# A change to a kernel

A Trainium2 kernel in Tile. Each change is traced through the code before it is run; then its result is given, and at the end why.

## The inputs

From the reference program:

~~~python
D_MODEL = 1024
BATCH = 1
SEQ = 4096
DEPTH = 1
DEC_BATCH = 8
DEC_SEQ = 8
PAST_LEN = 4096
PAGE_SIZE = 128
HEAD_DIM = 64
ATTN_HEADS = D_MODEL // 128
KV_HEADS = max(1, ATTN_HEADS // 4)
Q_PER_KV = ATTN_HEADS // KV_HEADS
ATTN_DIM = ATTN_HEADS * HEAD_DIM
KV_DIM = KV_HEADS * HEAD_DIM
WINDOW = 128
ATTN_BLOCK = WINDOW
MEM_HEADS = 4
MEM_DIM = MEM_HEADS * HEAD_DIM
N_MEM = 256
CONV_DIM = D_MODEL - ATTN_DIM - MEM_DIM
CONV_W = 3
CONV_BUF = CONV_W - 1
MIX_DIM = CONV_DIM + ATTN_DIM + MEM_DIM
IN_DIM = 4 * CONV_DIM + 2 * ATTN_DIM + 2 * KV_DIM + 2 * MEM_DIM
RMS_EPS = 1e-6
kernel_name = "hymba_conv_swa_sink_memxattn_step"
_drawn_inputs = setup_inputs
def setup_inputs(seed: int = 0) -> dict:
    key = jax.random.key(seed)
    ks = jax.random.split(key, 20)
    f32 = jnp.float32
    nrm = lambda k, shp, sc: jax.random.normal(k, shp, f32) * sc
    return {
        "x_prompt": nrm(ks[0], (BATCH, SEQ, D_MODEL), 1.0),
        "x_sample": nrm(ks[1], (DEC_BATCH, DEC_SEQ, D_MODEL), 1.0),
        "mem_prompt": nrm(ks[2], (BATCH, N_MEM, D_MODEL), 1.0),
        "cache_win_k": nrm(ks[3], (DEPTH, DEC_BATCH, WINDOW, KV_HEADS, HEAD_DIM), 1.0),
        "cache_win_v": nrm(ks[4], (DEPTH, DEC_BATCH, WINDOW, KV_HEADS, HEAD_DIM), 1.0),
        "state_conv": nrm(ks[5], (DEPTH, DEC_BATCH, CONV_BUF, CONV_DIM), 1.0),
        "cache_mem_k": nrm(ks[6], (DEPTH, DEC_BATCH, N_MEM, MEM_HEADS, HEAD_DIM), 1.0),
        "cache_mem_v": nrm(ks[7], (DEPTH, DEC_BATCH, N_MEM, MEM_HEADS, HEAD_DIM), 1.0),
        "norm_pre": 1.0 + nrm(ks[8], (DEPTH, D_MODEL), 0.05),
        "norm_post": 1.0 + nrm(ks[9], (DEPTH, D_MODEL), 0.05),
        "norm_mem": 1.0 + nrm(ks[10], (DEPTH, D_MODEL), 0.05),
        "w_in": nrm(ks[11], (DEPTH, D_MODEL, IN_DIM), D_MODEL ** -0.5),
        "conv_w": nrm(ks[12], (DEPTH, CONV_W, CONV_DIM), CONV_W ** -0.5),
        "attn_sinks": nrm(ks[13], (DEPTH, ATTN_HEADS), 0.5),
        "w_mem_kv": nrm(ks[14], (DEPTH, D_MODEL, 2 * MEM_DIM), D_MODEL ** -0.5),
        "w_out": nrm(ks[15], (DEPTH, MIX_DIM, D_MODEL), MIX_DIM ** -0.5),
    }
def setup_inputs(seed=0):
    import zlib
    import numpy as np
    out = dict(_drawn_inputs(seed))
    spreads = {}
    factors = {'attn_sinks': 8.0}
    for name, (base, spread) in spreads.items():
        noise = np.random.default_rng([zlib.crc32(name.encode()), seed]).standard_normal(out[name].shape)
        drawn = base * np.exp(spread * noise) if base else spread * noise
        out[name] = jnp.asarray(drawn.astype(out[name].dtype))
    for name, factor in factors.items():
        out[name] = (out[name] * factor).astype(out[name].dtype)
    return out
~~~

## The kernel

This version passes the check below. Parts that the changes do not touch are left out, as marked.

~~~python
from contextlib import ExitStack
import concourse.bass as bass
import concourse.tile as tile
from concourse import mybir
from concourse.masks import make_identity
from concourse._compat import with_exitstack
F32 = mybir.dt.float32
F32R = mybir.dt.float32r
U8 = mybir.dt.uint8
AF = mybir.ActivationFunctionType
ALU = mybir.AluOpType
AX = mybir.AxisListType
P = 128
D = 1024
KT = D // P
# ... lines 16 to 18 left out
NB = 8
NT = 4096 + NS
HW = 260
XR = 320
NBLK = NT // (2 * HW)
CT = 256
NCH = 4096 // CT
EPS = 1e-6
SCALE = 0.125
NEG = -3.0e38
PRODUCTS = (("A11", "B11"), ("A12", "B21"), ("S2", "T2"), ("S3", "T3"), ("S1", "T1"), ("S4", "B22"), ("A22", "T4"))
NP_ = len(PRODUCTS)
PHASES = (((8, 9), (14, 15), (16, 17), (12, 13)), ((0, 1), (2, 3), (4, 5), (6, 7)), ((10, 11), (18, 19), (20, 21)))
PLAIN_BLOCKS = 2
# ... lines 33 to 35 left out
def hybrid_layer(ctx: ExitStack, tc: tile.TileContext, a: dict):
    nc = tc.nc
    TE, V, S, G, DMA = nc.tensor, nc.vector, nc.scalar, nc.gpsimd, nc.sync
    const = ctx.enter_context(tc.tile_pool(name="const", bufs=1))
    tiny = ctx.enter_context(tc.tile_pool(name="tiny", bufs=3))
    gpre = const.tile([P, KT], F32, name="gpre")
    S.dma_start(gpre, a["gpre"])
    ident = const.tile([P, P], F32, name="ident")
# ... lines 44 to 57 left out
    wa = ctx.enter_context(tc.tile_pool(name="wa", bufs=3 * NP_))
# ... lines 59 to 69 left out
    def z_pool(where, name, w=2):
        return where.enter_context(tc.tile_pool(name=name, bufs=1))
    def open_phase(ph):
# ... lines 73 to 82 left out
        else:
            tp = [own.enter_context(tc.tile_pool(name=f"t2{n}", bufs=3)) for n in "ab"]
            z = [z_pool(own, n) for n in ("z8", "z9", "y0", "y1", "z10", "y2")]
            zp[2], zp[1] = [z[0], z[1], z[4]], [z[2], z[3], z[5]]
        if ph < 2:
            tp = own.enter_context(tc.tile_pool(name=f"t{ph}", bufs=(7, 9)[ph]))
# ... lines 89 to 110 left out
    late = []
    def flush():
        for fn in late:
# ... lines 114 to 121 left out
    def temp(name, which=None):
        if isinstance(tp, list):
            third["turn"] = 1 - third.get("turn", 0)
            return tp[third["turn"] if which is None else which].tile([P, 2 * HW], F32, tag="t", name=name)
# ... lines 126 to 130 left out
    def w_split(w, raw):
        copy = S.copy(w[:, 0], raw)
# ... lines 133 to 253 left out
        in_turn(V.tensor_tensor(x, x, rb.unsqueeze(1).to_broadcast([P, KH, HW]), op=ALU.mult))
# ... lines 255 to 269 left out
    def split(src, name):
        hi = hp.tile([P, KH, XR], F32R, tag="hi", name=f"hi{name}")[:, :, :HW]
        lo = hp.tile([P, KH, XR], F32R, tag="lo", name=f"lo{name}")[:, :, :HW]
        S.copy(hi, src)
        V.tensor_tensor(lo, src, f(hi), op=ALU.subtract)
        return hi, lo
    def product(w, h, bank, first=True, last=True):
# ... lines 277 to 314 left out
        V.tensor_tensor(lo, z, f(hi), op=ALU.subtract)
# ... lines 316 to 326 left out
        S.activation(th, z, AF.Tanh, scale=0.5)
        V.scalar_tensor_tensor(th, th, 1.0, z, op0=ALU.add, op1=ALU.mult)
# ... lines 329 to 337 left out
        S.activation(th, zg, AF.Tanh, scale=0.5)
        V.scalar_tensor_tensor(zg, th, 1.0, zg, op0=ALU.add, op1=ALU.mult)
# ... lines 340 to 344 left out
        V.scalar_tensor_tensor(zg, zb, 0.5, zg, op0=ALU.mult, op1=ALU.mult)
# ... lines 346 to 397 left out
    xs = {}
    steps = [(ph, b, p) for ph in range(3) for b in range(0 if ph else PLAIN_BLOCKS, NBLK) for p in range(NP_)]
# ... lines 400 to 430 left out
    def next_block(ph, b, p):
        nph, nb = (ph, b + 1) if b + 1 < NBLK else (ph + 1, 0)
# ... lines 433 to 534 left out
        for nb, o in {(0, 1): [(0, "B12")], (0, 2): [(0, "B22")], (0, 3): [(1, "B11")], (0, 4): [(1, "B21")],
                      (0, 6): [(1, "B12")], (0, 7): [(1, "B22")], (1, 2): [(2, "B11")], (1, 3): [(2, "B21")],
                      (1, 4): [(2, "B12")], (1, 5): [(2, "B22")]}.get((b, s), ()):
# ... lines 538 to 540 left out
        banks, zz[b] = {}, [[None, None], [None, None]]
# ... lines 542 to 564 left out
    S.mul(tiny.tile([P, 8], F32, tag="mx", name="table"), mhalf, 1.0)
# ... lines 566 to 568 left out
    for _ in range(9):
# ... lines 570 to 587 left out
    third = {}
    def third_start():
        keep = right.enter_context(tc.tile_pool(name="memkv", bufs=1, side="right"))
        third["mk"] = keep.tile([P, 2, 4, 256], F32R, name="mk")
        third["mkv"] = keep.tile([P, 2, 512], F32, name="mkv")
# ... lines 593 to 602 left out
        third["pre"] = right.enter_context(tc.tile_pool(name="pre", bufs=1, side="right"))
# ... lines 604 to 612 left out
        third[k] = xm, wm
# ... lines 614 to 619 left out
        tc.keep_in_program_order(S.activation(t, t, AF.Square, accum_out=mss[:, i : i + 1]))
# ... lines 621 to 624 left out
    def mem_product(k):
# ... lines 626 to 628 left out
        xs, wl = (third["parts"][:, 2 * (k % 3) + i].bitcast(F32R) for i in range(2))
        xs = xs.rearrange("p (a n) -> p a n", a=2)
# ... lines 631 to 635 left out
        V.tensor_tensor(wl, wm, f(wh), op=ALU.subtract)
        third["sum"] = k, xs, wh, wl
    def mem_sum():
        if "sum" not in third:
            return
        k, xs, wh, wl = third.pop("sum")
# ... lines 642 to 651 left out
    def mem_keys():
        mk, mkv = third["mk"], third["mkv"]
# ... lines 654 to 657 left out
        for hh in range(2):
# ... lines 659 to 664 left out
    def third_jobs(b, p):
        n = NP_ * (b - 1) + p
        jobs = []
        at = {4 * k // 3: k for k in range(KT)}
# ... lines 669 to 689 left out
    def first_chunk():
        mem_stack.close()
        third["work"] = mem_stack.enter_context(tc.tile_pool(name="work", bufs=5, side="right"))
# ... lines 693 to 722 left out
    wo, wo_raw = [[None, None] for _ in range(KT)], {}
# ... lines 724 to 730 left out
            wo_raw[j] = third["work"].tile([P, 512], F32, tag="u", name=f"wor{j}")
        DMA.dma_start(wo_raw[j], a["w_out"][k][:, 512 * h : 512 * h + 512])
    def wo_split(j):
        h, k = divmod(j, KT)
        wo[k][h] = wa.tile([P, 2, 512], F32R, tag="w", name=f"wo{k}_{h}")
# ... lines 736 to 749 left out
    def input_projection():
        for i, (ph, b, p) in enumerate(steps):
# ... lines 752 to 820 left out
            if p >= 5:
                ends = finish(ph, b, zz[b], p - 5)
                now = 2 if ph == 0 and b < NBLK - 1 else 1 if ph == 1 and b == 0 else len(ends)
# ... lines 824 to 829 left out
    chunks = {}
    def open_attention():
# ... lines 832 to 839 left out
        yp = ctx.enter_context(tc.tile_pool(name="yp", bufs=2, side="right"))
        bq = att.enter_context(tc.tile_pool(name="bq", bufs=1))
        places = {tag: att.enter_context(tc.tile_pool(name=tag, bufs=1 if tag == "yn" else 2))
                  for tag in ("sm", "p", "yn", "pt", "pv")}
        keys = att.enter_context(tc.tile_pool(name="keys", bufs=1))
        places["xpt"] = att.enter_context(tc.tile_pool(name="xpt", bufs=2))
        bp = {"k": keys, "vT": att.enter_context(tc.tile_pool(name="vT", bufs=1)), "q": bq}
        mixp = att.enter_context(tc.tile_pool(name="mixp", bufs=1))
        late = att.enter_context(tc.tile_pool(name="late", bufs=1))
# ... lines 849 to 855 left out
    def psum(tag, name):
        if ps is None:
# ... lines 858 to 860 left out
        return two_banks("x" if tag == "t" else "w", name)[:, 0]
    def two_banks(tag, name):
        return ps[tag].tile([P, 2, 512], F32, tag=tag, name=name)
    def work(shape, tag, name):
        if ps is None:
            return third["work"].tile(shape, F32, tag="u", name=name)
        return places[tag].tile(shape, F32, tag=tag, name=name)
    def both_values(o, left, right):
        n = len(left)
        for i in range(n):
            for half, steps in enumerate((left, right)):
                v, p = steps[i]
                cs = slice(64 * half, 64 * half + 64)
                TE.matmul(o[cs], v[:, cs], p, start=i == 0, stop=i == n - 1, tile_position=(0, 64 * half))
    left = [lambda queued: None]
    def finish_block(queued=False):
        fn, left[0] = left[0], lambda queued: None
        fn(queued)
    class Chunk:
        def __init__(self, c):
            self.c, self.rds = c, {}
            self.t0 = NS + CT * c
            self.ts = slice(self.t0, self.t0 + CT)
        def pool(self, tag):
            return third["pre"] if self.c == 0 or self.c % 2 else bp[tag]
        def load_keys(self):
            c, t0 = self.c, self.t0
            self.kst = self.pool("k").tile([P, 4, P + CT], F32R, tag="k", name=f"kst{c}")
# ... lines 889 to 891 left out
            for kvh in range(2):
                for half in range(2):
                    G.dma_start(self.kst[half * 64 : half * 64 + 64, 2 * kvh : 2 * kvh + 2, lo:],
                                  qd[:, 0, kvh * 64 : kvh * 64 + 64, t0 - P + lo : t0 + CT].rearrange("a p n -> p a n"))
            self.vT = self.pool("vT").tile([P, CT], F32, tag="vT", name=f"vT{c}")
            DMA.dma_start(self.vT, vd[:, self.ts])
        def load_queries(self):
            self.q = self.pool("q").tile([P, 12, CT], F32R, tag="q", name=f"q{self.c}")
            heads = lambda part, j, ts: qd[part, j : j + 2, :, ts].rearrange("j (v d) n -> d j v n", v=2)
            for part in range(2):
                for n, (i, j) in enumerate(((0, 1), (4, 3), (8, 5))):
                    half = (n == 2) ^ part
                    G.dma_start(self.q[64 * half : 64 * half + 64, i : i + 4, :].rearrange("p (j v) n -> p j v n", v=2),
                                heads(part, j, self.ts))
        def load_mix(self):
            if self.c % 3 == 0:
                self.mix = place.rearrange("p a k n -> p (a k n)")[:, : KT * CT].rearrange("p (k n) -> p k n", k=KT)
            else:
                self.mix = (yp if self.c % 3 == 2 else mixp).tile([P, KT, CT], F32, tag="mix", name=f"mix{self.c}", bufs=1)
            DMA.dma_start(self.mix, md[:, :, self.ts].rearrange("k p n -> p k n"))
        def values(self, vt_prev):
            c = self.c
            self.vts = [vt_prev]
            for i in range(2):
                if c == 0:
                    vt = third["vt"] if i else third["work"].tile([P, P], F32, tag="v", name="vt0_0", bufs=1)
                else:
                    vt = vp.tile([P, P], F32, tag="v", name=f"vt{c}_{i}")
                self.vts.append(vt)
                if c == 0:
                    self.value(i, psum("t", f"vtp{c}_{i}")[:, 0:P])
        def value(self, i, t):
            TE.transpose(t, self.vT[:, i * P : i * P + P], ident)
            S.mul(self.vts[1 + i], t, 0.5)
        def pairs(self):
            w = [self.window_pair(i) for i in range(2)]
            x = [self.cross_pair(i, [both for _, _, both in w]) for i in range(2)]
            if self.c:
                w = [(left, right, lambda: None) for left, right, _ in w]
            return [w[0], x[0], w[1], x[1]]
        def cross_pair(self, j, band_values):
            c, pts = self.c, [[], []]
            def both():
                banks = two_banks("w", f"wo{c}_{j}") if c else None
                o = banks[:, 0, CT:] if c else psum("pv", f"xo{c}_{j}")[:, :CT]
                both_values(o, *([(third["mkv"][:, kt, 256 + j * P : 256 + (j + 1) * P], pts[hh][kt]) for kt in range(2)]
                                 for hh in range(2)))
                if c:
                    band_values[j](banks[:, :, :CT])
# ... lines 941 to 959 stand in the diff
        def cross_unit(self, h, pts):
            c, nb = self.c, CT // P
            q = self.q[:, h]
            s = psum("s", f"xs{c}_{h}").rearrange("p (b k) -> p b k", b=nb)
# ... lines 964 to 970 stand in the diff
            pt = work([P, 2, CT], "xpt", f"xpt{c}_{h}")
            tt = two_banks("x", f"xt{c}_{h}") if c else None
            for kt in range(2):
                t = tt[:, kt] if c else psum("t", f"xt{c}_{h}_{kt}")
                for i in range(nb):
                    TE.transpose(t[:, i * P : (i + 1) * P], p[:, i, kt * P : (kt + 1) * P], ident)
                if c and h == 0:
                    self.value(kt, t[:, CT : CT + P])
                (S.copy if kt else V.tensor_copy)(pt[:, kt], t[:, :CT])
                pts.append(pt[:, kt])
        def window_pair(self, i):
            steps = [[], []]
            def both_halves(o):
                self.band_values(i, steps, o)
            def both():
                o = psum("pv", f"wo{self.c}_{i}")
                both_values(o, *steps)
                gate = self.mix[:, 4:8, i * P : i * P + P]
                V.tensor_tensor(gate, gate, o.rearrange("p (h q) -> p h q", h=4), op=ALU.mult)
            return *(self.window_unit(i, kvh, steps[kvh]) for kvh in range(2)), both if self.c == 0 else both_halves
        def band_values(self, i, steps, o, gated=True):
            o = o.rearrange("p a (h q) -> p a h q", h=4)
            for n in range(2):
                for kvh in range(2):
                    cs = slice(64 * kvh, 64 * kvh + 64)
                    v, p3 = steps[kvh][n]
                    TE.matmul(o[cs, n], v[:, cs], p3[:, :, 64 * n : 64 * n + 64], start=True, stop=False,
                              tile_position=(0, 64 * kvh))
            for n in range(2):
                for kvh in range(2):
                    cs, rs = slice(64 * kvh, 64 * kvh + 64), slice(64 - 64 * n, 128 - 64 * n)
                    v, p3 = steps[kvh][n]
                    TE.matmul(o[cs, 1 - n], v[rs, cs], p3[rs, :, 64 - 64 * n : 128 - 64 * n], start=False, stop=True,
                              tile_position=(64 - 64 * n, 64 * kvh))
            if gated:
                self.band_gate(i, o)
        def band_gate(self, i, o):
            gate = self.mix[:, 4:8, i * P : i * P + P].rearrange("p h (a q) -> p a h q", a=2)
            V.tensor_tensor(gate, gate, o, op=ALU.mult)
        def window_unit(self, i, kvh, steps):
            b = 2 * self.c + i
            first = b == 0
            sm = work([P, 4, P], "sm", f"sm{b}_{kvh}")
            ss = None if self.c == 0 else two_banks("w", f"ws{b}_{kvh}")
            for half in range(2):
                s = psum("s", f"ws{b}_{kvh}_{half}") if self.c == 0 else ss[:, half]
                s3 = s.rearrange("p (h k) -> p h k", h=2)
                for hh in range(2):
                    for part in range(2):
                        TE.matmul(s3[:, hh, :], self.q[:, 4 + 2 * (2 * half + hh) + kvh, i * P : i * P + P],
                                  self.kst[:, 2 * kvh + part, i * P : i * P + 2 * P], start=part == 0, stop=part == 1)
                S.copy(sm[:, 2 * half : 2 * half + 2, :], s3[:, :, P : 2 * P])
                V.copy_predicated(sm[:, 2 * half : 2 * half + 2, :], third["wmask"], third["negs"] if first else s3[:, :, 0:P])
# ... lines 1024 to 1026 left out
            self.window_transposes(b, kvh, sm, psum("t", f"wt{b}_{kvh}"), steps)
        def window_softmax(self, b, kvh, sm):
            self.window_shares(b, kvh, sm, *self.window_exps(b, kvh, sm))
        def window_exps(self, b, kvh, sm):
            mx = tiny.tile([P, 4], F32, tag="mx", name=f"wmx{b}_{kvh}")
            V.tensor_reduce(mx, sm, axis=AX.X, op=ALU.max)
            nm = tiny.tile([P, 4], F32, tag="nm", name=f"wnm{b}_{kvh}")
            V.scalar_tensor_tensor(nm, mx, -SCALE, third["nsink"][:, 4 * kvh : 4 * kvh + 4], op0=ALU.mult, op1=ALU.min)
            es = tiny.tile([P, 4], F32, tag="es", name=f"wes{b}_{kvh}")
            V.tensor_tensor(es, nm, third["sink"][:, 4 * kvh : 4 * kvh + 4], op=ALU.add)
            S.activation(es, es, AF.Exp)
            den = tiny.tile([P, 4], F32, tag="den", name=f"wden{b}_{kvh}")
            for hh in range(4):
                S.activation(sm[:, hh, :], sm[:, hh, :], AF.Exp, bias=nm[:, hh : hh + 1], scale=SCALE,
                             accum_out=den[:, hh : hh + 1])
            return den, es
        def window_shares(self, b, kvh, sm, den, es):
            V.tensor_tensor(den, den, es, op=ALU.add)
            rd = tiny.tile([P, 4], F32, tag="rd", name=f"wrd{b}_{kvh}")
            V.reciprocal(rd, den)
            V.tensor_tensor(sm, sm, rd.unsqueeze(2).to_broadcast([P, 4, P]), op=ALU.mult)
        def window_transposes(self, b, kvh, sm, t, steps):
            for hh in range(4):
                TE.transpose(t[:, hh * P : (hh + 1) * P], sm[:, hh, :], ident)
            self.window_masks(b, kvh, t, steps)
        def window_masks(self, b, kvh, t, steps):
            i, first = b % 2, b == 0
            pt = work([P, 512], "pt", f"wpt{b}_{kvh}")
            S.copy(pt, t)
            p3 = pt.rearrange("p (h q) -> p h q", h=4)
            if not first:
                pv = work([P, 512], "pv", f"wpv{b}_{kvh}")
                G.affine_select(pv.rearrange("p (h q) -> p h q", h=4), p3, pattern=[[0, 4], [-1, P]], compare_op=ALU.is_gt,
                                fill=0.0, base=0, channel_multiplier=1)
                steps.append((self.vts[i], pv if self.c == 0 else pv.rearrange("p (h q) -> p h q", h=4)))
            G.affine_select(p3, p3, pattern=[[0, 4], [1, P]], compare_op=ALU.is_ge, fill=0.0, base=0, channel_multiplier=-1)
            steps.append((self.vts[i + 1], pt if self.c == 0 else p3))
        def window_scores(self, i):
            b = 2 * self.c + i
            w = [two_banks("w", f"ws{b}_{kvh}") for kvh in range(2)]
            tasks = [(kvh, j % 2, j // 2) for kvh in range(2) for j in range(4)]
# ... lines 1068 to 1074 stand in the diff
                    first = part == kvh and col == 0
                    TE.matmul(out(kvh, col, bank), q(kvh, col, bank)[r], k(kvh, part)[r], start=first, stop=True,
                              skip_group_check=not first, **place)
            self.ws = w
        def window_probabilities(self, i):
            b, w = 2 * self.c + i, self.ws
            self.sms = [work([P, 4, P], "sm", f"sm{b}_{kvh}") for kvh in range(2)]
            for kvh, sm in enumerate(self.sms):
                s4, sm4 = w[kvh].rearrange("p a (h k) -> p a h k", h=2), sm.rearrange("p (a h) k -> p a h k", a=2)
                S.copy(sm4, s4[:, :, :, P : 2 * P])
                V.copy_predicated(sm4, third["wmask"].unsqueeze(1).to_broadcast([P, 2, 2, P]), s4[:, :, :, 0:P])
            dens = [self.window_exps(b, kvh, sm) for kvh, sm in enumerate(self.sms)]
            finish_block(True)
            for kvh, sm in enumerate(self.sms):
                self.window_shares(b, kvh, sm, *dens[kvh])
        def memory_scores(self, i):
            c, nb = self.c, CT // P
            x = two_banks("x", f"xs{c}_{i}").rearrange("p h (b k) -> p h b k", b=nb)
            for hh in range(2):
                q = self.q[:, 2 * i + hh]
# ... lines 1095 to 1101 stand in the diff
            for hh in range(2):
                for kt in range(2):
                    for n in range(CT // P):
                        TE.transpose(tx[:, hh, kt * CT + n * P : kt * CT + n * P + P], self.xps[hh][:, n, kt * P : kt * P + P], ident)
            for hh in range(2):
                pt = work([P, 2, CT], "xpt", f"xpt{c}_{2 * i + hh}")
                self.pts[hh] = [pt[:, kt] for kt in range(2)]
                (S.copy if hh else V.tensor_copy)(pt, tx[:, hh].rearrange("p (a n) -> p a n", a=2))
        def window_turns(self, i):
            b = 2 * self.c + i
            self.steps = [[], []]
            tw = two_banks("w", f"wt{b}")
            for kvh in range(2):
                for hh in range(4):
                    TE.transpose(tw[:, kvh, hh * P : (hh + 1) * P], self.sms[kvh][:, hh, :], ident)
# ... lines 1117 to 1128 stand in the diff
            gate = self.mix[:, 2 + i, :]
            V.tensor_tensor(gate, gate, banks[:, 0, CT:], op=ALU.mult)
    def chunk_load(c):
        if c < NCH:
            chunks[c] = Chunk(c)
            chunks[c].load_queries() if c == 2 else chunks[c].load_keys()
            chunks[c].load_keys() if c == 2 else chunks[c].load_queries()
    def transpose_to(dst, srcs, name):
        t = psum("t", name)
        off = 0
        for s_, r in srcs:
            TE.transpose(t[:r, off : off + P], s_, ident)
            off += P
        S.copy(dst, t[: srcs[0][1], :off])
    def sample_tokens():
        zs, lo = third["zs"], work([P, 4, P], "sm", "zs_lo").rearrange("p a n -> p (a n)")[:, : 7 * NS].rearrange("p (a n) -> p a n", n=NS)
        cols = lambda x: x[:, :, :NS].rearrange("j p n -> p j n")
        for part, (q, k, m) in enumerate(((zs[:, 0:4], zs[:, 4:5], zs[:, 10:12]), (lo[:, 0:4], lo[:, 4:5], lo[:, 5:7]))):
            for dst, j0, j1 in ((q, 3, 7), (k, 0, 1), (m, 1, 3)):
                DMA.dma_start(dst, cols(f(qd[part, j0:j1])))
        DMA.dma_start(zs[:, 5], vd[:, :NS])
        DMA.dma_start(zs[:, 6:10], cols(md[4:8]))
        DMA.dma_start(zs[:, 12:14], cols(md[2:4]))
        V.tensor_tensor(zs[:, 0:5], zs[:, 0:5], lo[:, 0:5], op=ALU.add)
        V.tensor_tensor(zs[:, 10:12], zs[:, 10:12], lo[:, 5:7], op=ALU.add)
    def sample_mem(bh):
        zs, nb = third["zs"], NB // 2
        big = (bq, third["pre"])[bh].tile([P, 12, CT], F32, tag="q", name=f"sq{bh}")
        km, (p, on, pt) = big[:, 0:8].rearrange("p (a b) n -> p a b n", a=2), (big[:, i] for i in (8, 9, 10))
        qb = big[:, 11].rearrange("p (j b c) -> p j b c", j=2, b=nb)
        vm = (mixp, yp)[bh].tile([P, KT, CT], F32, tag="mix", name=f"svm{bh}", bufs=1).rearrange("p (a b) n -> p a b n", a=2)
        bs = slice(nb * bh, nb * bh + nb)
# ... lines 1161 to 1164 left out
        for j in range(2):
            for hh in range(2):
                r = slice(hh * 64, hh * 64 + 64)
                G.tensor_copy(qb[r, j, :, (2 * j + hh) * 8 : (2 * j + hh) * 8 + 8],
# ... lines 1169 to 1171 left out
        for b in range(nb):
            for j in range(2):
                TE.matmul(s[32 * b : 32 * b + 32, :], qb[:, j, b, :], km[:, j, b, :], start=j == 0, stop=j == 1,
                          tile_position=(0, 32 * b))
        mx, nm, den, rd = (tiny.tile([P, 4], F32, tag=n, name=f"sm{n}{bh}") for n in ("mx", "nm", "den", "rd"))
        V.tensor_reduce(mx[:, 0:1], s, axis=AX.X, op=ALU.max)
        V.tensor_scalar(nm[:, 0:1], mx[:, 0:1], -SCALE, None, op0=ALU.mult)
        S.activation(p, s, AF.Exp, bias=nm[:, 0:1], scale=SCALE, accum_out=den[:, 0:1])
        V.reciprocal(rd[:, 0:1], den[:, 0:1])
        V.tensor_scalar(p, p, rd[:, 0:1], None, op0=ALU.mult)
        yield
        transpose_to(pt, [(p[:, kt * P : (kt + 1) * P], P) for kt in range(2)], f"smt{bh}")
        pt = pt.rearrange("p (a c) -> p a c", a=2)
        yield
        o = psum("pv", f"smo{bh}")[:, :256]
        for b in range(nb):
            c0 = 32 * b
            for kt in range(2):
                TE.matmul(o[c0 : c0 + 32, :], pt[:, kt, c0 : c0 + 32], vm[:, kt, b, :], start=kt == 0, stop=kt == 1,
                          tile_position=(0, c0))
        S.copy(on, o)
        yield
        t = psum("t", f"smot{bh}")
        t4 = t[:, :256].rearrange("p (j b c) -> p j b c", j=2, b=nb)
        for j in range(2):
            TE.transpose(t[:, j * P : (j + 1) * P], on[:, j * P : (j + 1) * P], ident)
        for j in range(2):
            for hh in range(2):
                r = slice(hh * 64, hh * 64 + 64)
                c0 = (2 * j + hh) * 8
                V.scalar_tensor_tensor(mix_s[r, 2 + j, :].rearrange("p (b t) -> p b t", b=NB)[:, bs], t4[r, j, :, c0 : c0 + 8],
                                       0.5, zs[r, 12 + j, :].rearrange("p (b t) -> p b t", b=NB)[:, bs],
                                       op0=ALU.mult, op1=ALU.mult)
        yield
    def sample_window():
        zs = third["zs"]
        keys = bp["k"].tile([P, 4, P + CT], F32, tag="k", name="skc").rearrange("p a n -> p (a n)")
# ... lines 1209 to 1212 left out
        msk = bp["vT"].tile([P, 4 * CT], U8, tag="vT", name="smask")[:, : 4 * 192].rearrange("p (a n) -> p a n", a=4)
        G.memset(qb, 0.0)
        for j in range(4):
            for kvh in range(2):
                r = slice(kvh * 64, kvh * 64 + 64)
# ... lines 1218 to 1223 left out
        values = third["pre"].tile([P, 4, P + CT], F32, tag="k", name="svc").rearrange("p a n -> p (a n)")
# ... lines 1225 to 1247 left out
        mx = tiny.tile([P, 4], F32, tag="mx", name="swmx")
# ... lines 1249 to 1251 left out
        nm = tiny.tile([P, 4], F32, tag="nm", name="swnm")
        V.tensor_scalar(nm, mx, -SCALE, scol[:, 1:2], op0=ALU.mult, op1=ALU.min)
        es = tiny.tile([P, 4], F32, tag="es", name="swes")
        S.activation(es, nm, AF.Exp, bias=scol[:, 0:1])
        den = tiny.tile([P, 4], F32, tag="den", name="swden")
        for i in range(4):
            S.activation(sm[i], sm[i], AF.Exp, bias=nm[:, i : i + 1], scale=SCALE, accum_out=den[:, i : i + 1])
        V.tensor_tensor(den, den, es, op=ALU.add)
        rd = tiny.tile([P, 4], F32, tag="rd", name="swrd")
# ... lines 1261 to 1264 left out
        pt = work([P, 512], "pt", "swpt")
        transpose_to(pt, [(sm[i][:, 0:P], P) for i in range(4)], "swt0")
        ptn = work([P, 512], "pv", "swptn")[:64]
        transpose_to(ptn, [(sm[i][:, P:192], 64) for i in range(4)], "swt1")
        pt = pt.rearrange("p (a b) -> p a b", a=4)
# ... lines 1270 to 1272 left out
        TE.matmul(o, vn, ptn, start=True, stop=False)
        for b in range(NB):
            c0 = (b % 2) * 64
            TE.matmul(o3[:, b, :], vc[:, b, :], pt[:, b // 2, c0 : c0 + 64], start=False, stop=b == NB - 1)
        for j in range(4):
            for kvh in range(2):
                r = slice(kvh * 64, kvh * 64 + 64)
                c0 = (kvh * 4 + j) * 8
                V.scalar_tensor_tensor(mix_s[r, 4 + j, :].rearrange("p (b t) -> p b t", b=NB), o3[r, :, c0 : c0 + 8], 0.5,
                                       zs[r, 6 + j, :].rearrange("p (b t) -> p b t", b=NB), op0=ALU.mult, op1=ALU.mult)
# ... lines 1283 to 1286 left out
    class Block:
# ... lines 1288 to 1293 left out
        def split(self):
            parts = lambda n: wa.tile([P, 2, 512], F32R, tag="w", name=n).rearrange("p a (b n) -> p (a b) n", n=P)
            b = self.b
            if b == 32:
                hi = mixp.tile([P, KT, CT], F32R, tag="mix", name="mh_s", bufs=1)[:, :, :P]
                S.copy(hi[:, :, 0:NS], mix_s)
                V.tensor_tensor(hi[:, :, NS:P], mix_s, f(hi[:, :, 0:NS]), op=ALU.subtract)
                self.hl = [hi]
                return
            src = chunks[b // 2].mix[:, :, (b % 2) * P : (b % 2) * P + P]
            hi, lo = parts(f"mh{b}"), parts(f"ml{b}")
            S.copy(hi, src)
            V.tensor_tensor(lo, src, f(hi), op=ALU.subtract)
            self.hl = [hi, lo]
        def run(self, last, starts):
            b, m = self.b, self.m
            yn = work([P, D], "yn", f"yn{b}")
            dst = a["o_ys"] if b == 32 else a["o_yp"][b * P : (b + 1) * P, :]
            st = tiny.tile([P, 4], F32, tag="ms", name=f"yst{b}")
            parts = [(0, 512), (512, 768), (768, D)] if last else [(0, 512), (512, D)]
            for p, (c0, c1) in enumerate(parts):
                acc = psum("z", f"y{b}_{p}")[:, : c1 - c0]
                j, passes = 0, 3 if m == P else 2
                for k in range(KT):
                    starts.get((p, k), lambda: None)()
                    if (p, k) == (0, 5):
                        finish_block()
                    for l, r in ((0, 0), (1, 0), (0, 1)) if m == P else ((0, 0), (0, 1)):
                        TE.matmul(acc, self.hl[l][:, k], wo[k][c0 // 512][:, r, c0 % 512 : c0 % 512 + c1 - c0], start=j == 0, stop=j == passes * KT - 1)
                        j += 1
                if m < P:
                    S.copy(yn[:m, c0:c1], acc[m : 2 * m])
                    V.tensor_tensor(acc[:m], acc[:m], yn[:m, c0:c1], op=ALU.add)
                end = last and p == 2
                if not end:
                    V.tensor_tensor(yn[:m, c0:c1], acc[:m], gpost[:m, c0:c1], op=ALU.mult)
                S.activation((psum("t", "sq") if end else acc)[:m, : c1 - c0], acc[:m], AF.Square, scale=float(D) ** -0.5, accum_out=st[:m, p : p + 1])
                if last and p == 1:
                    V.tensor_tensor(st[:m, 0:1], st[:m, 0:1], st[:m, 1:2], op=ALU.add)
            p = len(parts) - 1
            V.tensor_scalar(st[:m, 3:4], st[:m, 0:1], st[:m, p : p + 1], EPS, op0=ALU.add, op1=ALU.add)
            G.tensor_tensor(st[:m, 3:4], st[:m, 3:4], mhalf[:m, 0:1], op=ALU.pow)
            return lambda queued: self.finish(last, yn, st, acc, dst, queued)
        def finish(self, last, yn, st, acc, dst, queued):
            m = self.m
            if last:
                V.tensor_tensor(yn[:m, 768:D], acc[:m], gpost[:m, 768:D], op=ALU.mult)
            for cs in (slice(0, 512), slice(512, D)) if last else (slice(0, D),):
                x = V.scalar_tensor_tensor(self.xr[:m, cs], yn[:m, cs], st[:m, 3:4], self.xr[:m, cs], op0=ALU.mult, op1=ALU.add)
                if queued:
                    tc.keep_in_program_order(x)
                DMA.dma_start(dst[:, cs], self.xr[:m, cs])
    blocks = [Block(b) for b in (*range(31), 32, 31)]
    input_projection()
    open_attention()
    chunks[1].load_mix()
    blocks[0].load()
    blocks[1].load()
# ... lines 1352 to 1394 stand in the diff
            if i + 1 < len(blocks) and blocks[i + 1].b != 32:
                blocks[i + 1].split()
        if i != 1:
            split()
        if i + 2 < len(blocks):
            blocks[i + 2].load()
# ... lines 1401 to 1411 stand in the diff
    def late():
        if quarter[0] == 0:
            sample_tokens()
        for stage in sample_at.get(quarter[0], ()):
            next(stage, None)
        quarter[0] += 1
    turn = ExitStack()
    turn.enter_context(tc.manual_schedule(engines={mybir.EngineType.PE}))
    for i in range(31):
        if i == 26:
            turn.close()
        starts = starts_of(i)
        run(i, starts | ({(p, k): late for p in range(2) for k in (1, 3)} if i >= 26 else {}))
    for stage in stages:
        for _ in stage:
            pass
    run(31, {})
    run(32, {})
    finish_block()
    att.close()
_OUTS = {
    "o_yp": (4096, 1024), "o_ys": (64, 1024), "o_memk": (256, 256), "o_memv": (256, 256),
    "o_convp": (2, 128, 2), "o_convs": (2, 128, 8, 2), "o_kp": (128, 128), "o_vp": (128, 128),
    "o_kn": (128, 2, 64), "o_kc": (8, 120 * 128), "o_vc": (8, 120 * 128),
}
def _layout(np, i):
    x_p = i["x_prompt"][0]
    x_s = i["x_sample"].reshape(64, 1024)
    def tr(x):
        return x.T.reshape(8, 128, -1).transpose(1, 0, 2)
    o = {}
    o["x_p"], o["x_s"] = x_p, x_s
    o["xt0"] = tr(np.concatenate([x_s, x_p[:256]], 0))
    o["xt"] = np.stack([tr(x_p[256 + 384 * c : 640 + 384 * c]) for c in range(10)])
    w = i["w_in"][0]
    cols = []
    cat = np.arange
    for ct in range(2):
        for base in (256, 512, 768, 0):
# ... lines 1451 to 1482 left out
    for pr in range(4):
        bad[:, pr, :128] = np.arange(128)[None, :] <= t[:, None]
        nb, nt = np.arange(64) // 8, np.arange(64) % 8
        bad[:, pr, 128:] = ~((nb[None, :] == 2 * pr + b2[:, None]) & (nt[None, :] <= t[:, None]))
    o["smask"] = bad
    return {k_: np.ascontiguousarray(v_) for k_, v_ in o.items()}
def kernel(**inputs):
# ... lines 1490 to 1494 left out
    lay = _layout(_np, {k: _np.asarray(v) for k, v in inputs.items()})
    nc = _bacc.Bacc("TRN2", target_bir_lowering=False, num_devices=1)
    arrays, args = {}, {}
    for name, arr in lay.items():
        arrays[f"in_{name}"] = arr
        args[name] = nc.dram_tensor(f"in_{name}", arr.shape, _mybir.dt.from_np(arr.dtype), kind="ExternalInput").ap()
    for name, shape in _OUTS.items():
# ... lines 1502 to 1511 left out
    return (
        g["o_yp"].reshape(1, 4096, 1024),
        g["o_ys"].reshape(8, 8, 1024),
        g["o_kp"].T.reshape(1, 1, 128, 2, 64).copy(),
        g["o_vp"].T.reshape(1, 1, 128, 2, 64).copy(),
# ... lines 1517 to 1523 left out
~~~

## The check

Each version is built for the chip and then run in the instruction-level simulator with its race detector on. The run must end, and the outputs must be finite and agree with the reference within bounds. A version can fail by a data race, a semaphore race, a deadlock, NaN or inf, wrong values, a read of memory that it has not written, or a refusal by the build. The simulator fills memory that was never written with NaN and refuses most reads of bytes that still belong to an earlier tile. Tile gives a tile its slot at its first write; tiles of one tag take their slots in the order in which the code first writes them, while other ready work may be reordered; a deadlock over slots is found when the kernel is built.

## Change 1, to the kernel above

~~~diff
--- before.py
+++ after.py
@@ -941,19 +941,25 @@
                 gate = self.mix[:, 2 + j, :]
                 V.tensor_tensor(gate, gate, o, op=ALU.mult)
             return *(self.cross_unit(2 * j + hh, pts[hh]) for hh in range(2)), both
-        def cross_softmax(self, h, s, now=True):
+        def cross_maximum(self, h, s):
+            c, nb = self.c, CT // P
+            mx, nm = (tiny.tile([P, 4], F32, tag=n, name=f"x{n}{c}_{h}") for n in ("mx", "nm"))
+            V.tensor_reduce(mx[:, :nb], s, axis=AX.X, op=ALU.max)
+            V.tensor_scalar(nm[:, :nb], mx[:, :nb], -SCALE, None, op0=ALU.mult)
+            return nm
+        def cross_exps(self, h, s, nm):
             c, nb = self.c, CT // P
             p = work([P, nb, 256], "p", f"xp{c}_{h}")
-            mx, nm, den, rd = (tiny.tile([P, 4], F32, tag=n, name=f"x{n}{c}_{h}") for n in ("mx", "nm", "den", "rd"))
-            V.tensor_reduce(mx[:, :nb], s, axis=AX.X, op=ALU.max)
-            V.tensor_scalar(nm[:, :nb], mx[:, :nb], -SCALE, None, op0=ALU.mult)
+            den = self.rds[h] = tiny.tile([P, 4], F32, tag="den", name=f"xden{c}_{h}")
             for i in range(nb):
                 S.activation(p[:, i, :], s[:, i, :], AF.Exp, bias=nm[:, i : i + 1], scale=SCALE, accum_out=den[:, i : i + 1])
+            return p
+        def cross_shares(self, h, p=None):
+            nb, den = CT // P, self.rds[h]
+            rd = self.rds[h] = tiny.tile([P, 4], F32, tag="rd", name=f"xrd{self.c}_{h}")
             V.reciprocal(rd[:, :nb], den[:, :nb])
-            self.rds[h] = rd
-            if now:
+            if p is not None:
                 self.cross_factors(h, p)
-            return p
         def cross_factors(self, h, p):
             for i in range(CT // P):
                 G.tensor_scalar(p[:, i, :], p[:, i, :], self.rds[h][:, i : i + 1], 0.5, op0=ALU.mult, op1=ALU.mult)
@@ -964,7 +970,8 @@
             for i in range(nb):
                 for part in range(2):
                     TE.matmul(s[:, i, :], q[:, i * P : i * P + P], third["mk"][:, part, h, :], start=part == 0, stop=part == 1)
-            p = self.cross_softmax(h, s, False)
+            p = self.cross_exps(h, s, self.cross_maximum(h, s))
+            self.cross_shares(h)
             yield 1
             self.cross_factors(h, p)
             yield 1
@@ -1068,7 +1075,7 @@
             out = lambda kvh, col, bank: w[kvh][:, bank, 256 * col : 256 * col + 256]
             q = lambda kvh, col, bank: self.q[:, 4 + 2 * (2 * bank + col) + kvh, i * P : i * P + P]
             k = lambda kvh, part: self.kst[:, 2 * kvh + part, i * P : i * P + 2 * P]
-            for kvh, part in ((0, 0), (0, 1), (1, 1), (1, 0)):
+            for kvh, part in ((0, 0), (1, 0), (0, 1), (1, 1)):
                 for _, col, bank in sorted(t for t in tasks if t[0] == kvh):
                     r = slice(64 * bank, 64 * bank + 64) if part else slice(0, P)
                     place = {"tile_position": (64 * bank, 0)} if part else {}
@@ -1095,7 +1102,10 @@
                 for n in range(nb):
                     for part in range(2):
                         TE.matmul(x[:, hh, n], q[:, n * P : n * P + P], third["mk"][:, part, 2 * i + hh, :], start=part == 0, stop=part == 1)
-            self.xps = [self.cross_softmax(2 * i + hh, x[:, hh]) for hh in range(2)]
+            nms = [self.cross_maximum(2 * i + hh, x[:, hh]) for hh in range(2)]
+            self.xps = [self.cross_exps(2 * i + hh, x[:, hh], nms[hh]) for hh in range(2)]
+            for hh in range(2):
+                self.cross_shares(2 * i + hh, self.xps[hh])
         def memory_transposes(self, i):
             c, self.pts = self.c, [[], []]
             tx = two_banks("x", f"xt{c}_{i}")
@@ -1117,12 +1127,22 @@
             for kvh in range(2):
                 self.window_masks(b, kvh, tw[:, kvh], self.steps[kvh])
         def products(self, i):
-            c = self.c
-            banks = two_banks("w", f"wo{c}_{i}")
-            o = banks[:, 0, CT:]
-            both_values(o, *([(third["mkv"][:, kt, 256 + i * P : 256 + (i + 1) * P], self.pts[hh][kt]) for kt in range(2)]
-                             for hh in range(2)))
-            self.band_values(i, self.steps, banks[:, :, :CT], gated=False)
+            banks = two_banks("x", f"wo{self.c}_{i}")
+            o = banks[:, :, :CT].rearrange("p a (h q) -> p a h q", h=4)
+            for n in range(2):
+                for kvh in range(2):
+                    cs, rs = slice(64 * kvh, 64 * kvh + 64), slice(64 - 64 * n, 128 - 64 * n)
+                    v, p3 = self.steps[kvh][n]
+                    TE.matmul(o[cs, 1 - n], v[rs, cs], p3[rs, :, 64 - 64 * n : 128 - 64 * n], start=True, stop=False,
+                              tile_position=(64 - 64 * n, 64 * kvh))
+            for n in range(2):
+                for kvh in range(2):
+                    cs = slice(64 * kvh, 64 * kvh + 64)
+                    v, p3 = self.steps[kvh][n]
+                    TE.matmul(o[cs, n], v[:, cs], p3[:, :, 64 * n : 64 * n + 64], start=False, stop=True,
+                              tile_position=(0, 64 * kvh))
+            both_values(banks[:, 0, CT:], *([(third["mkv"][:, kt, 256 + i * P : 256 + (i + 1) * P], self.pts[hh][kt]) for kt in range(2)]
+                                            for hh in range(2)))
             return banks
         def gates(self, i, banks):
             self.band_gate(i, banks[:, :, :CT].rearrange("p a (h q) -> p a h q", h=4))
@@ -1352,43 +1372,40 @@
     gpost = third["gpost"]
     def first_half(h):
         c, i = divmod(h, 2)
+        before = (chunks[(h - 1) // 2], (h - 1) % 2) if 2 < h <= 2 * NCH else None
+        if before:
+            before[0].memory_transposes(before[1])
         if c < NCH:
             chunks[c].window_scores(i)
-        if 2 < h <= 2 * NCH:
-            chunks[(h - 1) // 2].memory_transposes((h - 1) % 2)
+        banks = before[0].products(before[1]) if before else None
+        new_v = c < NCH and i == 0
+        if new_v:
+            chunks[c].values(chunks[c - 1].vts[2])
+            banks = two_banks("x", f"vtp{c}") if banks is None else banks
+            t = [banks[:, 1, CT + n * P : CT + n * P + P] for n in range(2)]
+            for n in range(2):
+                TE.transpose(t[n], chunks[c].vT[:, n * P : n * P + P], ident)
         if c < NCH:
             chunks[c].window_probabilities(i)
-            if i == 0:
-                chunks[c].values(chunks[c - 1].vts[2])
-                chunk_load(c + 1)
-            elif c + 1 < NCH:
-                chunks[c + 1].load_mix()
+        if before:
+            before[0].gates(before[1], banks)
+        if new_v:
+            for n in range(2):
+                S.mul(chunks[c].vts[1 + n], t[n], 0.5)
+            chunk_load(c + 1)
+        elif c + 1 < NCH:
+            chunks[c + 1].load_mix()
     def second_half(h):
         c, i = divmod(h, 2)
         if c < NCH:
             chunks[c].memory_scores(i)
-        banks = None
-        if 2 < h <= 2 * NCH:
-            banks = chunks[(h - 1) // 2].products((h - 1) % 2)
-        new_v = c < NCH and i == 0
-        if new_v:
-            banks = two_banks("w", f"vtp{c}") if banks is None else banks
-            t = [banks[:, 1, CT + n * P : CT + n * P + P] for n in range(2)]
-            for n in range(2):
-                TE.transpose(t[n], chunks[c].vT[:, n * P : n * P + P], ident)
-        if c < NCH:
             chunks[c].window_turns(i)
-        if 2 < h <= 2 * NCH:
-            chunks[(h - 1) // 2].gates((h - 1) % 2, banks)
-        if new_v:
-            for n in range(2):
-                S.mul(chunks[c].vts[1 + n], t[n], 0.5)
-    EARLY = {4: (first_half, 2), 15: (second_half, 2), 17: (first_half, 3), 22: (second_half, 3), 24: (first_half, 4),
-             28: (second_half, 4), 31: (first_half, 5), 37: (second_half, 5), 40: (first_half, 6)}
+    EARLY = {4: (first_half, 2), 12: (second_half, 2), 18: (first_half, 3), 24: (second_half, 3), 29: (first_half, 4),
+             35: (second_half, 4), 40: (first_half, 5)}
     def starts_of(b):
         steps = {n - 16 * b: (f_, h) for n, (f_, h) in EARLY.items() if n // 16 == b}
         if b >= 2:
-            steps |= {4: (first_half, b + 4), 12: (second_half, b + 4)} if b > 2 else {12: (second_half, b + 4)}
+            steps |= {4: (first_half, b + 3), 12: (second_half, b + 3)} if b > 2 else {12: (second_half, b + 3)}
         return {(n // 8, n % 8): lambda f_=f_, h=h: f_(h) for n, (f_, h) in steps.items()}
     def run(i, starts):
         def split():
@@ -1401,11 +1418,11 @@
         if blocks[i].b == 32:
             blocks[i].split()
         if i == 1:
-            starts[1, 4] = lambda before=starts[1, 4]: (before(), split())
+            starts[1, 5] = lambda before=starts[1, 5]: (before(), split())
         left[0] = blocks[i].run(i == len(blocks) - 1, starts)
     stages = [sample_mem(0), sample_mem(1), sample_window()]
     sample_at = {}
-    for i, quarters in enumerate(((1, 3, 5, 7, 9), (8, 11, 13, 15, 16), (0, 8, 10, 12))):
+    for i, quarters in enumerate(((4, 7, 9, 11, 13), (12, 15, 16, 17, 19), (2, 12, 14, 16))):
         for n in quarters:
             sample_at.setdefault(n, []).append(stages[i])
     quarter = [0]
~~~

### Trace

1. Hunks in order.
 - `cross_softmax` becomes `cross_maximum`, `cross_exps` and `cross_shares`. Tags `mx`, `nm`, `den`, `rd` of `tiny` (bufs=3) and `p` are touched; `self.rds[h]` holds `den`, then `rd`.
 - `cross_unit` calls the three in sequence.
 - `window_scores`: the pass order changes from (0,0),(0,1),(1,1),(1,0) to (0,0),(1,0),(0,1),(1,1). PSUM tag `w`.
 - `memory_scores`: both maxima, then both exps, then both shares.
 - `products`: its banks move from tag `w` to `x`; half-row band matmuls come first, full-row ones second, memory values last.
 - `first_half`/`second_half`: transposes, products, value transposes and gates move into `first_half`; the `EARLY` and steady tables shift.
 - `run`: the deferred split moves from `starts[1, 4]` to `starts[1, 5]`.
 - `sample_at`: later quarters.

2. Softmax pieces. For `memory_scores` the first writes are mx0, nm0, mx1, nm1, then p0 with den0, p1 with den1, then rd0, rd1. At most two tiles of each tag are live against three buffers. `cross_shares` reads `den` out of `self.rds[h]` on the line before it stores `rd` there, so the name is bound. `self.cross_factors(h, p)` then reads `rd` after `V.reciprocal(rd[:, :nb], den[:, :nb])`. In `cross_unit`, `cross_shares(h)` has `p=None`, and `cross_factors` follows after the yield. Operands stay in SBUF for G. The arithmetic is the same as before.

3. `window_scores` by hand. `tasks` holds (kvh, col, bank), and the sorted visits per kvh are (col0,bank0), (col0,bank1), (col1,bank0), (col1,bank1). The flag is the printed, unchanged line `first = part == kvh and col == 0`, passed as `start=first`.
 - Pass (0,0): part == kvh, so col 0 starts banks 0 and 1 of `w[0]`; col 1 finds clear bits and overwrites.
 - Pass (1,0): part 0 differs from kvh 1, so nothing starts. All four matmuls go into `w[1]` without a start.
 - Pass (0,1): no start; it adds to `w[0]`. Correct.
 - Pass (1,1): part == kvh, so col 0 starts each bank of `w[1]`.
 
 Question: does the start in the last pass harm the (1,0) result? The Trainium skill's PSUM page says that a `first_mm` matmul clears the bits of the whole 2 KiB bank in the quadrants it writes and overwrites its own columns. So col 0, part 1 overwrites the part 0 scores in columns 0..255. The later col 1 matmul has no start, but its bits were just cleared, so it overwrites columns 256..511 as well.

 In the old order (1,1) preceded (1,0), so its start was the first write to `w[1]`. Now the whole part 0 term of kv head 1 is lost. Part 0 uses `slice(0, P)`, all 128 rows; part 1 uses 64 rows at `tile_position` 64*bank. Only the 64-row term survives.

4. What follows from step 3. `S.copy(sm4, s4[:, :, :, P : 2 * P])` and `copy_predicated` read every column of `w[1]`, and all were written in pass (1,1). The leftover scores enter a max, an exp and a normalisation, which remain finite if those scores are finite. The output for kv head 1 is then a softmax over the wrong scores, for every `window_scores` call from h=2 on.

 Could the un-started pass (1,0) fail earlier? It adds where old bits are set and overwrites where they are clear, and its result is discarded. `skip_group_check=not first` is true for those matmuls, so the group check is skipped. Whether the simulator counts the accumulation onto an earlier tile's bytes as a refused read is not settled by printed lines, so this stays a smaller possibility.

5. `products`. The first loop, n=0, takes rows 64..127 into bank 1; n=1 takes rows 0..63 into bank 0, both with start. kvh selects partitions 0..63 or 64..127, which are separate quadrants. The second loop, n=0, adds full rows to bank 0; n=1 adds to bank 1. The starts come first here. `both_values` starts in bank 0 at `CT:` and clears that bank's bits, but the band sums of bank 0 are already complete and data is untouched.

 Different row tiles in one bank: the two half-row groups go to different banks, and each full-row matmul occupies the earlier one's rows. This order holds, in contrast to step 3.

6. Value transposes. `banks[:, 1, CT + n * P : CT + n * P + P]` ends at column 512 for n=1, inside the bank, and no group in bank 1 is still open. At h=2 `banks` is None and a fresh `x` tile is taken. `S.mul(chunks[c].vts[1 + n], t[n], 0.5)` precedes `window_turns` of that h, whose masks append the first of those tiles. `chunk_load(c + 1)` comes after the transposes that read `vT`. Slot order for `x` is tx, banks, then scores, each with readers already issued; the buffer count is left out.

7. The split against the moved gates. `gates(i)` multiplies `self.mix[:, 2 + i, :]`, all 256 tokens of the chunk, by memory pair i. A block's split reads all KT rows of its 128 tokens. So even block 2c needs both pairs' gates, and the pair 1 gates are issued in `first_half(2c + 2)`.
 - Block 2 (c=1): `first_half(4)` at n=29 is run 1, (1,5). The deferred split at `starts[1, 5]` runs after it. Correct.
 - Block 3: split at the start of run 2, its gates at the same n=29. Correct.
 - Block 4 (c=2): it needs `first_half(6)`. `EARLY` ends with `40: (first_half, 5)`, and run 2 adds `second_half(5)`. Run 3 has `4: (first_half, b + 3)`, that is `first_half(6)` at (0,4). But run 3 calls `if i != 1: split()` before `blocks[i].run(...)`, so block 4 is split first.

 The old schedule issued `second_half(6)` with these gates in run 2 at step 12, one run earlier. Now `S.copy(hi, src)` for block 4 takes `mix[:, 3]` before its multiplication by the memory values.

8. Middle and last trips of step 7. Run 15 splits block 16 (c=8), which needs `first_half(18)`; this is placed at (0,4) of run 15, again late. Run 29 splits block 30 (c=15), which needs `first_half(32)` at (0,4) of run 29: late as well. Odd blocks are in time: block 5 is split at run 4, after run 3. Tile orders the split's read before the later gate write by program order, so no race arises; the value read is simply ungated.

9. The sample quarters start after `sample_tokens()` at quarter 0. Five runs (26 to 30) give 20 quarters, 0..19, and the largest entry is 19. The final `for stage in stages` loop drains the rest. The left-out parts of the generators cannot be judged.

10. Weighing. Two deterministic numeric faults: kv head 1's window scores lose their part 0 term from chunk 1 on, and even blocks from 4 on are split before memory pair 1 is gated. Both give finite, large differences in `o_yp` on every schedule. A refused stale accumulation in pass (1,0) is possible but unproven. The forecast is wrong values.

Verdict before the run: it gives wrong values (chance of passing: 3 in 100).

### Result

The version read memory that it had not written, or went out of bounds.

~~~text
RuntimeError: Attempt to read data for psum tensor ws2_1_12016 (id: 363) accessed memory that's potentially conflicting with
  - c2_7_2_5_11812 (line 102, id: 358)
~~~

## Trying a fix

Step 3 found it, and step 4 suspected this refusal: `ws2_1`, id 363, is `w[1]` at h=2; pass (1,0) accumulates unstarted onto bytes of `c2_7_2_5`, id 358. The start must follow the new order. Step 7's early even-block splits need repair too: they must follow `first_half`.

~~~diff
--- before.py
+++ after.py
@@ -1080,5 +1080,5 @@
                     r = slice(64 * bank, 64 * bank + 64) if part else slice(0, P)
                     place = {"tile_position": (64 * bank, 0)} if part else {}
-                    first = part == kvh and col == 0
+                    first = part == 0 and col == 0
                     TE.matmul(out(kvh, col, bank), q(kvh, col, bank)[r], k(kvh, part)[r], start=first, stop=True,
                               skip_group_check=not first, **place)
@@ -1412,5 +1412,5 @@
             if i + 1 < len(blocks) and blocks[i + 1].b != 32:
                 blocks[i + 1].split()
-        if i != 1:
+        if i % 2 == 0 or not starts:
             split()
         if i + 2 < len(blocks):
@@ -1418,6 +1418,7 @@
         if blocks[i].b == 32:
             blocks[i].split()
-        if i == 1:
-            starts[1, 5] = lambda before=starts[1, 5]: (before(), split())
+        if i % 2 and starts:
+            at = (1, 5) if i == 1 else (0, 4)
+            starts[at] = lambda before=starts[at]: (before(), split())
         left[0] = blocks[i].run(i == len(blocks) - 1, starts)
     stages = [sample_mem(0), sample_mem(1), sample_window()]
~~~

Part 0 is now first for both heads: col 0 starts each bank, col 1 finds clear bits, and part 1 adds. Odd runs 3 to 29 split the next even block after `first_half(i + 3)` at (0, 4), when both memory pairs are gated. Run 31 has empty `starts` and splits at once. The split tiles are needed only in the next run. Left-out PSUM buffer counts and sample stages could still hide a fault, but a pass is more likely. Chance of passing: 80 in 100.

The patched version passed the check.

The run confirms that the refused read is gone and the outputs agree in the check; the patched version was not run on a chip. The flag cures the fault and keeps the new pass order. The deferred splits were not tested alone, so their need rests on the recount in step 7; they give up the start-of-run split of even blocks from 4 to 30. The guess about left-out buffer counts met no fault.

## Why change 1 failed

The rule is on the PSUM page of the Trainium skill: a matmul without `first_mm` adds wherever a written-bit is set, and adding reads the old bytes. Before the change, pass (1,1) came before (1,0), so kv head 1's starting pass was the first into `w[1]`.

A chip would be harmed (not run): the `start` in pass (1,1) clears the bits, so kv head 1 loses its part 0 scores.

The trace in hindsight. Step 4 went wrong: "Whether the simulator counts the accumulation onto an earlier tile's bytes as a refused read is not settled by printed lines". The same step had just said that such a matmul "adds where old bits are set", which is a read, and the check's own text refuses a read of bytes that still belong to an earlier tile. `skip_group_check` was brought in there, though nothing printed ties it to that refusal. That the result was later discarded does not undo the read, which comes before the overwrite. Step 10 therefore ranked a fault seen only in the final outputs above one met in pass (1,0) of h=2.

Step 1 lists the transposes among what moves into `first_half`, but `memory_transposes` was already called there and only moves ahead of `window_scores`; nothing fails by it. Step 2's "three buffers" fits only the tags of `tiny`: the pool of `p` has two, which its two live tiles just fill, so nothing fails there. The arithmetic of step 3 holds. Steps 7 and 8 also recount correctly: block 4 is split at the start of run 3, before `first_half(6)` at (0,4). The refusal at h=2 ended the run before that fault could show, and the patched version moves the split behind the gates.

To carry over. When the order of matmul passes into a PSUM tile is changed, list for each bank and quadrant its first matmul and check that it carries `start`, or that the region was zeroed first, and that no later `start` falls there while a sum is still open. Where the first matmul has neither, it adds wherever a written-bit is set: count that accumulation as a read of the earlier tile's bytes, even where a later `start` discards the sum.
